# A change to a kernel

A Trainium2 kernel in raw Bass. Each change is traced through the code before it is run; then its result is given, and at the end why.

## The inputs

From the reference program:

~~~python
D_MODEL = 1024
BATCH = 1
SEQ = 512
DEPTH = 2
CHUNK = 64
Q_BLOCK = 128
EPS = 1e-6
MLA_HEADS = 6
MLA_Q_RANK = 256
MLA_KV_RANK = 128
MLA_NOPE = 64
MLA_ROPE = 32
MLA_V = 64
ROPE_THETA = 10000.0
DIFF_HEADS = 6
DIFF_QK = 32
DIFF_V = 2 * DIFF_QK
CH_HEADS = 4
CH_HD = 64
CH_LEFT = 8
CH_BAND = (CH_LEFT + 1) * CHUNK
REL_MAX = 256
N_REL = REL_MAX + CHUNK
MLA_WIDTH = MLA_HEADS * MLA_V
DIFF_WIDTH = DIFF_HEADS * DIFF_V
CH_WIDTH = CH_HEADS * CH_HD
MIX_WIDTH = MLA_WIDTH + DIFF_WIDTH + CH_WIDTH
IN_MLA = MLA_Q_RANK + MLA_KV_RANK + MLA_ROPE
IN_DIFF = 2 * DIFF_HEADS * 2 * DIFF_QK + DIFF_HEADS * DIFF_V
IN_CH = 3 * CH_WIDTH
IN_WIDTH = IN_MLA + IN_DIFF + IN_CH
D_FF = 2816
CONV_W = 3
HEAD_DIM = 64
ROT_DIM = HEAD_DIM // 4
ROPE_THETA_2 = 500000.0
A_Q_HEADS = 8
A_KV_HEADS = 2
A_WINDOW = 128
B_GROUPS = ((128, 1), (512, 4), (2048, 16))
N_B_GROUPS = 3
B_HEADS_PER_GROUP = 4
D_FF_2 = 4 * D_MODEL
PLE_DIM = 256
N_BRANCHES = 2
LN_EPS = 1e-5
B_W = B_HEADS * HEAD_DIM
def setup_inputs(seed=0):
    out = dict(first_inputs(seed))
    for name, value in second_inputs(seed + 1).items():
        if name != "x":
            out[name + "_2"] = value
    return out
def setup_inputs(seed=0):
    import zlib
    import numpy as np
    out = dict(_drawn_inputs(seed))
    spreads = {}
    factors = {'attn_norm': 3.848,
     'mla_q_norm': 8.0,
     'mla_kv_norm': 5.795,
     'diff_norm': 24.944,
     'mla_out_norm': 23.451,
     'chunk_out_norm': 26.044,
     'ffn_norm': 7.211,
     'ffn_conv_b': 6.729,
     'final_norm': 82.061,
     'b_gate_2': 114.825,
     'a_sink_2': 200.0,
     'b_ple_gate_2': 5.865}
    for name, (base, spread) in spreads.items():
        noise = np.random.default_rng([zlib.crc32(name.encode()), seed]).standard_normal(out[name].shape)
        drawn = base * np.exp(spread * noise) if base else spread * noise
        out[name] = __import__('jax').numpy.asarray(drawn.astype(out[name].dtype))
    for name, factor in factors.items():
        out[name] = (out[name] * factor).astype(out[name].dtype)
    return out
~~~

## The kernel

This version passes the check below. Parts that the changes do not touch are left out, as marked.

~~~python
import math
from contextlib import ExitStack
import numpy as np
import concourse.bass as bass
from concourse import mybir
F32 = mybir.dt.float32
F32R = mybir.dt.float32r
I32 = mybir.dt.int32
U8 = mybir.dt.uint8
ALU = mybir.AluOpType
ACT = mybir.ActivationFunctionType
AX = mybir.AxisListType
P = 128
S = 512
NTB = S // P
D = 1024
NC_ = D // P
L = 2
# ... lines 19 to 25 left out
CH_H, CH_HD, CHUNK, REL_MAX = 4, 64, 64, 256
# ... lines 27 to 38 left out
_COLS = [("attn_norm", 8, L), ("ffn_norm", 8, L), ("q_norm", 2, L), ("kv_norm", 1, L), ("mla_out", 3, L),
         ("diff_norm", 3, L), ("ch_out", 2, L), ("conv", 4 * 44, L), ("final", 8, 1), ("lam", 128, L),
         ("b_gate", 16, L), ("b_ple", 8, L), ("ln1_g", 8, L), ("ln1_b", 8, L), ("ln2_g", 8, L), ("ln2_b", 8, L),
         ("sink", 8, L)]
# ... lines 43 to 45 left out
    for _i in range(_l):
        COL[_n, _i] = _at
        _at += _w
N_ALL = _at
# ... lines 50 to 57 stand in the diff
ITEM_AT = {24: "Q0", 25: "K0", 26: "Q1", 27: "V0", 28: "V1", 29: "Q2", 30: "Q3", 31: "K1", 32: "Q4", 33: "Q5", 34: "K2",
           35: "V2", 36: "V3"}
TILES_1 = 4 + len(ORDER_1) + 8 + 2 * FF1_C + 8 * len(FF1_GROUPS)
def tile_1(l, name):
# ... lines 62 to 64 left out
BANK = []
for _n, _ring in ([(4, (0, 1, 2, 3)), (len(ORDER_1), (2, 3)), (8 + 2 * FF1_C + 8 * len(FF1_GROUPS), (0, 1, 2, 3))] * L
                  + [(5, (0, 1, 2, 3)), (12 + 2 * NC_, (2, 3)), (2 * NC_ + 8 + 16 * FF2_GROUPS + 16, (0, 1, 2, 3))] * L):
    BANK += [_ring[_i % len(_ring)] for _i in range(_n)]
USE = [BANK[:_i].count(BANK[_i]) for _i in range(len(BANK))]
class Seq:
# ... lines 71 to 77 stand in the diff
    at = [k * its // (4 * n_tiles) for k in range(4 * n_tiles)]
    return [at.count(it) for it in range(its)], at[3::4]
class Task:
    def __init__(self, maps, n, kind, scale, vs, base, oc, qb, first, last, **more):
        self.maps, self.n, self.kind, self.scale, self.vs = maps, n, kind, scale, vs
        self.base, self.oc, self.qb, self.first, self.last = base, oc, qb, first, last
        self.more = more
def build(nc, xt, weights, cols, k1, k2, relb, pos_row, pos_col, pt, out):
    ctx = ExitStack()
    with ctx:
        sem = lambda n: ctx.enter_context(nc.semaphore(n))
# ... lines 89 to 107 left out
        sq = [place(f"sq{i}", [P, S], F32, take(KB2)) for i in range(4)]
        rx = place("rx", [P, S], F32, take(KB2))
        tmp = [place(f"tmp{i}", [P, S], F32, take(KB2)) for i in range(3)]
# ... lines 111 to 116 left out
        bias = place("bias", [P, CH_H, S], F32, tab_at)
# ... lines 118 to 120 left out
        kc2 = place("kc2", [P, N_K2 + N_ALL - N_COLS], F32, tab_at)
# ... lines 122 to 126 left out
        own = start + size - own_at
# ... lines 128 to 174 left out
        O2m = carve(v2_at, own_at + own)
        ohi = O2m("ohi", [P, 6, S], F32R)
        olo = O2m("olo", [P, 6, S], F32R)
        gate_s += [place(f"gate_t{i}", [P, S], F32, own_at + i * KB2) for i in range(2)]
        gate_s += [O2m(f"gate_o{i}", [P, S]) for i in range(4)]
        assert len(gate_s) == 2 * NC_
        O2p = carve(own_at, own_at + own)
# ... lines 182 to 193 stand in the diff
        rinv = lambda k: rinvs[:, k:k + 1]
        esk = lambda s: small[:, 64 + s % 16:65 + s % 16]
        var = small[:, 80:112].rearrange("p (t w) -> p t w", w=8)
        sdv = small[:, 112:144].rearrange("p (t w) -> p t w", w=8)
        rst = small[:, 144:176].rearrange("p (t w) -> p t w", w=8)
# ... lines 199 to 203 left out
        fac = small[:, 240:272]
        rstx = small[:, 288:292]
        ident = kc1[:, K1["ident"]:K1["ident"] + P]
        ones = kc1[:, K1["ones"]:K1["ones"] + 1]
# ... lines 208 to 213 stand in the diff
            c = COL[name, layer] + j
            if c < N_COLS:
                return col[:, c:c + 1]
            c += N_K2 - N_COLS
            return kc2[:, c:c + 1]
# ... lines 219 to 223 left out
        d_free = [sem(f"d_free{i}") for i in range(4)]
        v_free = sem("v_free")
        x_in = [sem(f"x_in{c}") for c in range(NC_)]
        out_done = sem("out_done")
# ... lines 228 to 234 stand in the diff
        sq_ready = sem("sq_ready")
        sq_used = sem("sq_used")
        sum_done = sem("sum_done")
        x_summed = sem("x_summed")
        mean_ready = sem("mean_ready")
        row_rooted = sem("row_rooted")
# ... lines 241 to 243 left out
        rs_ready = sem("rs_ready")
# ... lines 245 to 249 left out
        bc_ready = sem("bc_ready")
# ... lines 251 to 323 left out
        def tasks_2(l):
            ts = []
            for h in range(A_QH):
                for qb in range(NTB):
# ... lines 328 to 331 left out
                    ts.append(Task([(stack[4 + h % 2][:, qb * P:(qb + 1) * P],
                                     stack[2 * kv][:, k0 * P:k1_ * P], stack[2 * kv + 1][:, k0 * P:k1_ * P])], n, "sink", HD ** -0.5, [v2[:, kb, kv * 64:kv * 64 + 64] for kb in range(k0, k1_)],
                                   0, None, qb, False, False, out=ao[h // 2][:, qb, 64 * (h % 2):64 * (h % 2) + 64], at=len(ts) + 1, stacked=48 * l + 5 + h,
                                   add=kc2[:, K2["wa"] + off:K2["wa"] + off + n], sink=pcol("sink", l, h)))
            for g in range(B_G):
                for h in range(B_HG):
                    for qb in range(NTB):
# ... lines 339 to 344 left out
                        ts.append(Task([(stack[4 + h % 2][:, qb * P:(qb + 1) * P], stack[2 * (h % 2)][:, k0 * P:k1_ * P],
# ... lines 346 to 348 left out
                                       add=kc2[:, at:at + n], m=md[:, qb, 0, g, h:h + 1], d=md[:, qb, 1, g, h:h + 1], g=g,
# ... lines 350 to 441 left out
        def _(pe):
# ... lines 443 to 460 left out
            def dense(n, src, nk, need=None, between=None):
                if need is not None and n > 1:
                    for j in range(2):
                        pe.wait_ge(w_split, q.unit + j + 1)
                        if USE[q.tile + j]:
                            pe.wait_ge(d_free[BANK[q.tile + j]], USE[q.tile + j])
                    for kc in range(nk):
                        if between and kc == between[0]:
                            between[1]()
                        pe.wait_ge(lo_ready, need + kc + 1)
                        w = slice(kc * P, (kc + 1) * P)
                        for j in range(2):
                            slot = (q.unit + j) % 4
                            last = product(ps[:, BANK[q.tile + j], :], (whi[slot][:, w], wlo[slot][:, w]),
                                           (src[0][:, kc, :], src[1][:, kc, :]), kc == 0, kc == nk - 1, None)
                            if kc == nk - 1:
                                last.then_inc(w_used, 1)
                    q.unit += 2
                    q.tile += 2
                    n -= 2
                    need = None
                u0, t0 = q.unit, q.tile
                kcs = list(range(nk))
                def four(i, js):
                    for j in js:
                        free = USE[t0 + j]
                        tile((u0 + j) % 4, BANK[t0 + j], 0, P, P, src, kcs, need, i * 4 + (u0 + j + 1),
                             (i + free) if t0 >= 4 else (free if free else None)).then_inc(w_used, 1)
                if n >= 6:
                    with pe.Fori(0, n // 4) as i:
                        four(i, range(4))
                    for j in range(n // 4 * 4, n):
                        four(0, [j])
                else:
                    four(0, range(n))
                q.unit += n
                q.tile += n
# ... lines 498 to 504 left out
            def sums():
# ... lines 506 to 508 left out
            def first_sums():
                bank = BANK[q.tile]
# ... lines 511 to 593 left out
                        for tile_n in t.more.get("after", ()):
# ... lines 595 to 667 left out
            def keep_busy(n, rows):
                for _ in range(n):
                    nc.tensor.matmul(ps[:, 2, :], ident, rows, start=True, stop=True)
            pe.wait_ge(par_in, 48)
            keep_busy(3, kc1[:, 0:S])
            for l in range(L):
                a, b = in_buf[l], 1 - in_buf[l]
                A, B = (hi[a], lo[a]), (hi[b], lo[b])
                need = q.chunk
# ... lines 677 to 685 left out
                def item(name):
                    kind, j = name[0], int(name[1])
                    unit = {"Q": j // 3, "K": 2, "V": 2}[kind]
                    slot, bank, free = (q.unit + unit) % 4, BANK[q.tile], USE[q.tile]
# ... lines 690 to 704 left out
                def fill(it):
                    bank = BANK[q.tile]
                    if QUARTERS.get(it):
                        quarters(QUARTERS[it], A)
                    elif it == AT_STATS:
                        pe.wait_ge(d_free[bank], USE[q.tile])
                        pe.wait_ge(sq_ready, q.sq + 3)
# ... lines 712 to 716 left out
                        last.then_inc(sq_used, 3)
                        q.sq += 3
                        q.tile += 1
                    elif it == AT_SPREAD:
                        pe.wait_ge(rs_ready, q.norm + 1)
                        for w in range(2):
                            pe.wait_ge(d_free[BANK[q.tile + w]], USE[q.tile + w])
                            last = spread(BANK[q.tile + w], wide(w))
                        last.then_inc(bc_ready, 1)
# ... lines 726 to 739 left out
                need = q.chunk
                q.chunk += NC_
                dense(8, A, NC_, need, (4, turn_last))
                need = q.chunk
                q.chunk += NC_
                for i, g in enumerate(FF1_GROUPS):
                    if i == 0:
                        dense(2, B, NC_, need)
                        input_norm()
                        dense(1, B, NC_)
                        input_spread()
                        dense(2 * g - 3, B, NC_)
                    else:
                        dense(2 * g, B, NC_)
                    fneed = q.chunk
# ... lines 755 to 761 stand in the diff
                    last = nc.tensor.matmul(ps[:, 5, tb:tb + 1], root_row[:, tb * P:(tb + 1) * P], ones[0:1, :],
                                            start=True, stop=True)
                last.then_inc(sum_done, 1)
                pe.wait_ge(rs_ready, q.norm + 1)
                spread(4, wide(0)).then_inc(bc_ready, 1)
                q.norm += 1
                keep_busy(2, kc2[:, K2["cos"]:K2["cos"] + S])
            pe.wait_ge(r_ready, q.bca)
            pe.wait_ge(aux_in, 32 + 16 * L)
            pe.wait_ge(sq_used, q.sq + NC_ - 1)
            nc.tensor.matmul(ps[0:1, 4, :], one_avg, rx[:, :], start=True, stop=False)
            q.sq += NC_
            pe.wait_ge(sq_ready, q.sq)
            nc.tensor.matmul(ps[0:1, 4, :], one_avg, sq[(q.sq - 1) % 4][:, :], start=False, stop=True).then_inc(sq_used, 1)
# ... lines 776 to 792 stand in the diff
                q.chunk += NC_
                dense(5, A, NC_, need)
                values(4, 2, 384, A, need, natural)
                values(4, 2, 512, A, need, by4)
                all_read()
                attention(l, TASKS["2", l], slots_2, lambda it: quarters(FILL[it], A) if it < len(FILL) else None)
# ... lines 799 to 821 left out
                for pair in range(2):
                    bank = ps[:, OT_BANK[4 + pair], :]
                    if pair:
                        pe.wait_ge(lo_ready, oneed + 1)
                    for g in range(B_G):
                        pe.wait_ge(ob_scaled, 6 * l + 3 * pair + g + 1)
                        for tb in range(NTB):
                            last = nc.tensor.matmul(bank[:, tb * P:(tb + 1) * P] if g == 0 else bank[:, tb:S:4],
                                                    bo[2 * g + pair][:, tb, :], ident, start=(g == 0 and tb == 0),
                                                    stop=(g == B_G - 1 and tb == NTB - 1))
                    last.then_inc(o_turned, 1)
                quarters(4 * N_COMBINE, A)
                q.chunk += 6
                pe.wait_ge(lo_ready, oneed + 6)
                for c in range(NC_):
                    tile(q.unit % 4, BANK[q.tile], 0, P, P, M, range(4), None, q.unit + 1, USE[q.tile]).then_inc(part_done, 1)
                    q.tile += 1
                    tile(q.unit % 4, BANK[q.tile], 4 * P, P, P, M, (4, 5), None, q.unit + 1, USE[q.tile]).then_inc(w_used, 1)
                    q.tile += 1
# ... lines 841 to 865 stand in the diff
            q = Seq()
            V = nc.vector
            step = [0]
            def link(ins):
                step[0] += 1
                ins.then_inc(dve_step, 1)
                dve.wait_ge(dve_step, step[0])
            def tile_ready(last=True):
                if last:
                    dve.wait_ge(w_used, q.unit + 1)
                    q.unit += 1
                else:
                    dve.wait_ge(part_done, q.part + 1)
                    q.part += 1
            def free():
                b = d_free[BANK[q.tile]]
                q.tile += 1
                return b
            def low(src, dst, i):
                dve.wait_ge(hi_ready, q.chunk + 1)
                V.tensor_tensor(dst[1][:, i, :], src, dst[0][:, i, :].bitcast(F32), ALU.subtract).then_inc(lo_ready, 1)
                q.chunk += 1
            def produce(n, val, dst, at=0, where=None):
                where = where or (lambda i, k: tmp[k % 2][:, :])
                v0 = q.val
                for i in range(n + 1):
                    if i < n:
                        if i >= 2:
                            dve.wait_ge(lo_ready, q.chunk)
# ... lines 895 to 898 left out
            def add_square(c, n=NC_):
                q.sq += 1
                dve.wait_ge(sq_ready, q.sq)
                to, so_far = (rx[:, :] if n < NC_ - 1 or c == n - 1 else acc), (rx[:, :] if n < NC_ - 1 else acc)
                if c == 1:
                    V.tensor_tensor(to, sq[(q.sq - 2) % 4][:, :], sq[(q.sq - 1) % 4][:, :], ALU.add).then_inc(sq_used, 2)
                elif c > 1:
                    dve.wait_ge(sq_used, q.sq - 1)
                    V.tensor_tensor(to, so_far, sq[(q.sq - 1) % 4][:, :], ALU.add).then_inc(sq_used, 1)
            def add_x(c):
                if 0 < c < NC_ - 1:
                    if c > 1:
                        dve.wait_ge(x_summed, q.mu)
                    V.tensor_tensor(rx[:, :] if c == NC_ - 2 else acc, x[:, 0, :] if c == 1 else acc, x[:, c, :],
                                    ALU.add).then_inc(x_summed, 1)
                    q.mu += 1
# ... lines 915 to 997 left out
                        V.tensor_tensor_reduce(out=slots(it)[0][it % 4][:, 0:t.n], in0=ps[:, S_BANK[s % 3], 0:t.n], in1=t.more["add"],
                                               scale=-t.scale, scalar=3.0e38, op0=ALU.add, op1=ALU.min,
                                               accum_out=m_ap).then_inc(s_free, 1)
                        if t.kind == "sink":
                            dve.wait_ge(s_free, s + 1)
                            V.tensor_scalar(m_ap, t.more["sink"], -1.0, m_ap, ALU.mult, ALU.min).then_inc(ngm_ready, 1)
# ... lines 1004 to 1079 left out
            for l in range(L):
                a, b = in_buf[l], 1 - in_buf[l]
                A, B = (hi[a], lo[a]), (hi[b], lo[b])
# ... lines 1083 to 1124 left out
                def side(it):
# ... lines 1126 to 1145 left out
                    if it == AT_STATS + 1:
                        q.sq += 3
                        dve.wait_ge(sq_used, q.sq)
                        sums = ps[:, bank_of("stats"), 0:8].rearrange("p (t w) -> p t w", w=2)
# ... lines 1150 to 1210 left out
                V.tensor_scalar(fac[:, 28:32], ss[:, 48:52], 1.0 / 256, EPS, ALU.mult, ALU.add).then_inc(var_ready, 1)
                low_turned(0)
                q.sd += 1
                dve.wait_ge(sd_ready, q.sd)
                V.reciprocal(fac[:, 28:32], fac[:, 28:32]).then_inc(fac_ready, 1)
# ... lines 1216 to 1227 left out
                for g in FF1_GROUPS:
                    for c in range(g):
                        fc = ff + c
                        cw = lambda tap, j: pcol("conv", l, tap * 44 + j)
                        for k in range(2):
                            tile_ready()
                            scaled(hb[k][:, 2:S + 2], BANK[q.tile]).then_inc(free(), 1)
                        for k in range(2):
                            q.aux += 1
                            dve.wait_ge(act_step, q.aux)
# ... lines 1238 to 1240 left out
                            V.scalar_tensor_tensor(out=cv[k], in0=hb[k][:, 0:S], scalar=cw(0, j), in1=cv[k],
                                                   op0=ALU.mult, op1=ALU.add).then_inc(tab_ready, 1)
                        q.aux += 1
                        dve.wait_ge(act_step, q.aux)
                        o = fv[q.val % 2]
                        dve.wait_ge(lo_ready, q.chunk - 1)
                        V.tensor_tensor(o, gt[:, :], cv[0], ALU.mult).then_inc(val_ready, 1)
# ... lines 1248 to 1251 left out
            def factor_from_row():
                q.sums += 1
                dve.wait_ge(sum_done, q.sums)
                V.reciprocal(rst[:, :, 0], ps[:, 5, 0:4]).then_inc(rs_ready, 1)
                q.norm += 1
                dve.wait_ge(bc_ready, q.norm)
            q.sq += 1
            factor_from_row()
            produce(NC_, lambda c, o: V.scalar_tensor_tensor(out=o, in0=x[:, c, :], scalar=pcol("final", 0, c), in1=ps[:, 4, :],
                                                             op0=ALU.mult, op1=ALU.mult),
# ... lines 1262 to 1276 stand in the diff
                        if i >= 2:
# ... lines 1278 to 1283 stand in the diff
                    if i and not last:
                        dve.wait_ge(hi_ready, q.chunk + 1)
# ... lines 1286 to 1291 stand in the diff
            dve.wait_ge(aux_in, 32 + 16 * L)
            for l in range(L):
                def rope_tile(dst, r):
                    tile_ready()
                    bank = BANK[q.tile]
                    dve.wait_ge(rope_done, q.rope)
                    q.rope += 1
                    link(V.tensor_tensor(tmp[0][:, :], ps[:, bank, :], sin2, ALU.mult))
                    V.tensor_tensor(tmp[2][:, :], ps[:, bank, :], cos2, ALU.mult).then_inc(free(), 1)
                    link(V.stream_shuffle(tmp[1][:, :], tmp[0][:, :], swap8))
# ... lines 1302 to 1305 left out
                    V.tensor_tensor(to, a_, b_, ALU.add).then_inc(rope_done, 1)
                def stack_low(src, high, low, r, n_high):
                    dve.wait_ge(stack_hi, n_high)
                    to = (low, low) if low is not None else (high,)
                    for dst, rows in zip(to, (other(r), r)):
                        V.tensor_tensor(dst[rows, :], src[r, :], high[r, :].bitcast(F32), ALU.subtract).then_inc(stack_lo, 1)
# ... lines 1312 to 1321 left out
                def dilated(it):
# ... lines 1323 to 1330 left out
                    if 2 <= n < A_QH + 12 and it % 4 in (0, 1):
                        parts, r, ropes, need = head_2(l, n)
# ... lines 1333 to 1347 left out
                V.tensor_tensor(by_g(e_w), by_g(ws[:, :, 0, :, :]), low_m.to_broadcast([P, 8, 4, 3]),
                                ALU.subtract).then_inc(wexp_in, 1)
# ... lines 1350 to 1355 left out
                for pair in range(2):
                    for g in range(B_G):
# ... lines 1358 to 1360 left out
                        V.tensor_tensor(o4, o4, f.to_broadcast([P, NTB, 2, 64]), ALU.mult).then_inc(ob_scaled, 1)
                for c in range(1, 6):
                    low(ob(c), (ohi, olo), c)
                for c in range(NC_):
                    dve.wait_ge(lo_ready, q.chunk - 1)
                    o = tmp[q.val % 2]
                    for k in range(2):
                        dve.wait_ge(gate_ready, 2 * NC_ * l + 2 * c + k + 1)
                        tile_ready(last=(k == 1))
                        V.tensor_tensor((o, tmp[2])[k][:, :], gate_s[2 * c + k][:, :], ps[:, BANK[q.tile], :],
                                        ALU.mult).then_inc(free(), 1)
                    for k in (2, 1):
                        dve.wait_ge(d_free[BANK[q.tile - k]], USE[q.tile - k] + 1)
                    V.tensor_tensor(o[:, :], o[:, :], tmp[2][:, :], ALU.add).then_inc(val_ready, 1)
                    q.val += 1
                    low(o[:, :], B, c)
                for c in range(NC_):
# ... lines 1378 to 1387 stand in the diff
                        dve.wait_ge(relu_done, 8 * (FF2_GROUPS * l + g) + c + 1)
                        V.scalar_tensor_tensor(out=o, in0=ps[:, bank, :], scalar=0.0, in1=sq[c % 4][:, :],
                                               op0=ALU.max, op1=ALU.mult).then_inc(free(), 1)
                        dve.wait_ge(d_free[bank], USE[q.tile - 1] + 1)
                        low(o, B, c)
                    for c in range(NC_):
# ... lines 1394 to 1416 stand in the diff
            q = Seq()
            A_ = nc.scalar.activation
            act.dma_start(kc1[:, :], k1).then_inc(par_in, 16)
# ... lines 1420 to 1423 left out
            def high(src, dst, i, **kw):
                A_(dst[0][:, i, :], src, ACT.Identity if kw else ACT.Copy, **kw).then_inc(hi_ready, 1)
# ... lines 1426 to 1431 left out
            def square(src):
                if q.sq >= 4:
                    act.wait_ge(sq_used, q.sq - 3)
                A_(sq[q.sq % 4][:, :], src, ACT.Square).then_inc(sq_ready, 1)
                q.sq += 1
            def x_written(c):
                t = q.tile - NC_ + c
                act.wait_ge(d_free[BANK[t]], USE[t] + 1)
            def prep(gain, dst, ready=True):
                for c in range(NC_):
# ... lines 1442 to 1445 left out
                    A_(dst[0][:, c, :], x[:, c, :], ACT.Copy, scale=gain(c)).then_inc(hi_ready, 1)
                for c in range(NC_):
                    square(x[:, c, :])
            def root(n_cols):
# ... lines 1450 to 1458 stand in the diff
                    q.unit += 1
                else:
                    act.wait_ge(part_done, q.part + 1)
                    q.part += 1
            def free():
                b = d_free[BANK[q.tile]]
                q.tile += 1
                return b
            def take_values(dst, n_units, n, at, scale=None):
                q.unit += n_units
                act.wait_ge(w_used, q.unit)
                for tb in range(NTB):
                    kw = {"scale": rstx[:, tb:tb + 1]} if scale else {}
                    A_(dst[:, tb, at:at + n], ps[:, 4 + tb, 0:n], ACT.Copy, **kw).then_inc(v_free, 1)
            def attention_1(ts, slots, side):
                n = len(ts)
                for it in range(n + 3):
                    if it < n:
                        t, pb = ts[it], slots(it)[0]
                        for m in range(len(t.maps)):
# ... lines 1479 to 1481 left out
                            A_(p_ap, p_ap, ACT.Exp, bias=ngm(s), scale=-1.0, accum_out=rsum(s)).then_inc(exp_done, 1)
                            q.s += 1
                    if 0 <= it - 2 < n:
# ... lines 1485 to 1488 left out
                        A_(slots(i)[1][t.id % 2][:, 0:t.n], ps[:, TO_BANK[i % 3], 0:t.n], ACT.Copy).then_inc(pt_ready, 1)
                    side(it)
            def attention(ts, slots, side):
                n = len(ts)
                for it in range(n + 3):
                    if it < n:
                        t, s = ts[it], ts[it].s0
                        act.wait_ge(s_free, s + 1)
                        if t.kind == "sink":
                            q.sink += 1
                            act.wait_ge(ngm_ready, q.sink)
                            A_(esk(s), t.more["sink"], ACT.Exp, bias=ngm(s))
                        p_ap = slots(it)[0][it % 4][:, 0:t.n]
                        A_(p_ap, p_ap, ACT.Exp, bias=t.more.get("m", ngm(s)), scale=-1.0,
                           accum_out=t.more.get("d", rsum(s))).then_inc(exp_done, 1)
# ... lines 1504 to 1518 left out
            for l in range(L):
                a, b = in_buf[l], 1 - in_buf[l]
                A, B = (hi[a], lo[a]), (hi[b], lo[b])
# ... lines 1522 to 1546 left out
                def side(it):
# ... lines 1548 to 1566 left out
                    elif it - 1 in ITEM_AT:
                        name = ITEM_AT[it - 1]
                        kind, j, bank = name[0], int(name[1]), bank_of(name)
# ... lines 1570 to 1580 left out
                    elif it == AT_FACTOR:
                        q.var += 1
                        act.wait_ge(var_ready, q.var)
                        A_(fac[:, 0:28], fac[:, 0:28], ACT.Sqrt).then_inc(sd_ready, 1)
                    if it in (AT_KR + 2, 28):
                        if it == AT_KR + 2:
                            act.wait_ge(rope_done, l + 1)
                        for h in ((0, 1), (2, 3, 4, 5))[it == 28]:
                            A_(mk[b][h][64:128, :], kr[64:128, :], ACT.Copy).then_inc(kcopy, 1)
# ... lines 1590 to 1593 left out
                if l + 1 < L:
                    act.dma_start(bias[:, :, :], relb[l + 1]).then_inc(aux_in, 16)
                else:
                    act.dma_start(kc2[:, :], k2).then_inc(aux_in, 16)
                for b_ in (2, 3):
                    act.wait_ge(d_free[b_], q.freed(b_))
                q.var += 1
                act.wait_ge(var_ready, q.var)
                A_(fac[:, 28:32], fac[:, 28:32], ACT.Sqrt).then_inc(sd_ready, 1)
                gains = ([pcol("diff_norm", l, i) for i in range(3)] + [pcol("mla_out", l, i) for i in range(3)]
                         + [pcol("ch_out", l, i) for i in range(2)])
                for c in range(NC_):
                    q.chunks += 1
                    act.wait_ge(chunk_turned, q.chunks)
                    A_(A[0][:, c, :], ps[:, C_BANK[c % 4], :], ACT.Copy, scale=gains[c]).then_inc(hi_ready, 1)
# ... lines 1609 to 1613 left out
                act.wait_ge(bc_ready, q.norm)
                A_(rx[:, :], ps[:, 4, :], ACT.Copy).then_inc(r_ready, 1)
                ff = 0
                for g in FF1_GROUPS:
                    for c in range(g):
                        fc = ff + c
                        for k in range(2):
                            j = fc + 22 * k
                            act.wait_ge(d_free[BANK[q.tile]], USE[q.tile] + 1)
                            q.tile += 1
                            q.unit += 1
                            A_(cv[k], hb[k][:, 2:S + 2], ACT.Identity, bias=pcol("conv", l, 3 * 44 + j),
                               scale=pcol("conv", l, 2 * 44 + j)).then_inc(act_step, 1)
                        tabs += 2
                        act.wait_ge(tab_ready, tabs)
                        A_(gt[:, :], cv[1], ACT.Silu).then_inc(act_step, 1)
                        split_high(1, A, c, where=lambda i, k: fv[k % 2])
                    ff += g
                    q.tile += 8
                    q.unit += 8
            for c in range(NC_):
# ... lines 1635 to 1651 stand in the diff
                    src = tmp[(q.val - 1) % 2][:, :]
                    if not last:
                        high(src, A, c, bias=pcol(b_, l, c))
                    A_(x[:, c, :], src, ACT.Identity, bias=pcol(b_, l, c)).then_inc(o_done if last else x_back, 1)
            for l in range(L):
                q.tile += 5
                q.unit += 5
                act.wait_ge(rope_done, L + 17 * l + 5)
                def stack_high(src, high, low, r):
                    for rows in (r, other(r)) if low is not None else (r,):
                        A_(high[rows, :], src[r, :], ACT.Copy).then_inc(stack_hi, 1)
# ... lines 1663 to 1669 left out
                def gate(j):
                    tile_ready()
                    A_(gate_s[j][:, :], ps[:, BANK[q.tile], :], ACT.Identity,
                       bias=pcol("b_gate", l, 8 * (j % 2) + j // 2)).then_inc(free(), 1)
# ... lines 1674 to 1693 left out
                A_(e_all, e_all, ACT.Exp, scale=-1.0).then_inc(wexp, 1)
# ... lines 1695 to 1702 left out
                for b in (2, 3):
                    act.wait_ge(d_free[b], q.freed(b))
                for c in range(NC_):
                    for k in range(2):
                        gs = gate_s[2 * c + k]
                        A_(gs[:, :], gs[:, :], ACT.Sigmoid).then_inc(gate_ready, 1)
                    q.tile += 2
                    q.unit += 1
                    q.part += 1
# ... lines 1712 to 1720 stand in the diff
                        act.wait_ge(d_free[BANK[q.tile]], USE[q.tile] + 1)
                        q.tile += 1
# ... lines 1723 to 1741 stand in the diff
    def unit(*parts):
        u = np.zeros((P, UNIT), np.float32)
        at = 0
        for w in parts:
            k = w.shape[0] // P
            v = w.reshape(k, P, w.shape[1]).transpose(1, 0, 2).reshape(P, -1)
            u[:, at:at + v.shape[1]] = v
            at += v.shape[1]
        units.append(u)
# ... lines 1751 to 1791 left out
    for l in range(L):
# ... lines 1793 to 1804 left out
            unit(a["w_branch_a_2"][l][:, m], a["w_branch_b_2"][l][:, m])
        full(a["w_out_2"][l])
        for g in range(FF2_GROUPS):
# ... lines 1808 to 1815 stand in the diff
    cols = np.zeros((P, N_ALL), np.float32)
    def put(name, l, v):
        n = v.size // P
        cols[:, COL[name, l]:COL[name, l] + n] = v.reshape(n, P).T
    for l in range(L):
        for name, key in (("attn_norm", "attn_norm"), ("ffn_norm", "ffn_norm"), ("q_norm", "mla_q_norm"),
                          ("kv_norm", "mla_kv_norm"), ("mla_out", "mla_out_norm"), ("diff_norm", "diff_norm"),
                          ("ch_out", "chunk_out_norm"), ("b_gate", "b_gate_2"), ("b_ple", "b_ple_gate_2"),
# ... lines 1824 to 1830 left out
def constants():
# ... lines 1832 to 1845 left out
    k2 = np.zeros((P, N_K2), np.float32)
    c3 = np.arange(384)[None] - P
    k2[:, K2["wa"]:K2["wa"] + 384] = np.where(abs(p - c3) > 128, NEG, 0.0)
    k2[:, K2["w0"]:K2["w0"] + 384] = np.where(abs(p - c3) > 64, NEG, 0.0)
    c1 = np.arange(P)[None]
    k2[:, K2["w1"]:K2["w1"] + P] = np.where(abs(p - c1) > 64, NEG, 0.0)
    k2[:, K2["w2"]:K2["w2"] + P] = np.where((p - c1) % (B_DIL[2] // B_RES[2]) != 0, NEG, 0.0)
    inv = np.float32(500000.0) ** (-np.arange(0, 16, 2, dtype=np.float32) / np.float32(16))
    ang = (np.arange(S, dtype=np.float32)[:, None] * inv[None]).astype(np.float32)
    cos, sin = np.cos(ang.astype(np.float64)).T, np.sin(ang.astype(np.float64)).T
    k2[:, K2["cos"]:K2["cos"] + S] = 1
    for b in (0, 64):
# ... lines 1858 to 1863 stand in the diff
        k2[:, K2["own"] + r * P:K2["own"] + (r + 1) * P] = (c1 // 4 == p % 32) & (c1 % 4 == r)
    return k1, k2
def kernel(**inputs):
# ... lines 1867 to 1869 left out
    k1, k2 = constants()
# ... lines 1871 to 1889 left out
~~~

## The check

Each version is built for the chip and then run in the instruction-level simulator with its race detector on. The run must end, and the outputs must be finite and agree with the reference within bounds. A version can fail by a data race, a semaphore race, a deadlock, NaN or inf, wrong values, a read of memory that it has not written, or a refusal by the build. The simulator fills memory that was never written with NaN and refuses most reads of bytes that still belong to an earlier tile. The race detector takes semaphore waits and drains, with what follows from them, as order. Queue order serves between TensorE's matmuls and transposes, except in the row-tile case below; on another engine it does not order a compute instruction's write after an earlier compute instruction's read, whatever the distance. It also counts as data races, when nothing orders them, two engines on one PSUM bank and 32-partition quadrant, reads included; two matmuls from different row tiles of one tiling mode into one bank and quadrant; and two Pool instructions in which different Q7 cores both read or both write the same 16 partitions, the cores being counted from each operand's start partition. A wait on an engine's compute instruction covers its earlier compute instructions. Most reads of SBUF or PSUM bytes last written under another tensor's name are refused, padding included.

## Change 1, to the kernel above

~~~diff
--- before.py
+++ after.py
@@ -50,8 +50,8 @@
 N_COLS = COL["b_gate", 0]
 K1 = dict(mask=0, ident=512, halves=640, ones=642, inv=643, sign=644, qs=645)
 N_K1 = 648
-K2 = dict(wa=0, w0=384, w1=768, w2=896, cos=1024, sin=1536, own=2048, avg=2560, eps=2561)
-N_K2 = 2563
+K2 = dict(wa=0, w0=384, w1=768, w2=896, cos=1024, sin=1536, own=2048, avg=2560, eps=2561, avg0=2563)
+N_K2 = 2564
 ORDER_1 = ["cq0", "ck0", "cc0", "cc1", "cc2", "dq1", "stats", "dk1", "kr", "sp0", "sp1", "dq2", "dk2", "cq1", "ck1",
            "Q0", "K0", "Q1", "V0", "V1", "Q2", "Q3", "K1", "Q4", "Q5", "K2", "V2", "V3"]
 FULL = ["cq0", "ck0", "cc0", "cc1", "cc2", "dq1", "dk1", "kr", "dq2", "dk2", "cq1", "ck1"]
@@ -71,7 +71,7 @@
     def __init__(self):
         self.unit = self.tile = self.part = self.vgrp = self.chunk = self.val = self.sq = self.norm = 0
         self.s = self.task = self.o = self.x = self.rope = self.kcopy = self.bca = self.bcd = self.mu = 0
-        self.sink = self.on = self.chunks = self.root = self.mean = self.back = self.sd = self.var = self.sums = self.aux = self.quarter = self.pair = 0
+        self.sink = self.on = self.chunks = self.root = self.mean = self.back = self.sd = self.var = self.sums = self.aux = self.quarter = self.pair = self.ln = self.sig = 0
     def freed(self, bank):
         return BANK[:self.tile].count(bank)
 def pieces(n_tiles, its):
@@ -182,12 +182,13 @@
         praw = O2p("praw", [P, 2, S])
         phi = O2p("phi", [P, 2, S], F32R)
         plo = O2p("plo", [P, 2, S], F32R)
+        pes = [O2p(f"pes{i}", [P, S]) for i in range(NC_)]
         ps = ctx.enter_context(nc.psum_tensor("ps", [P, 8, 512], F32))
         S_BANK, TO_BANK, C_BANK = (4, 5, 6), (7, 0, 1), (4, 5, 6, 7)
         MD_BANK, W_BANK, OT_BANK = 4, 5, (6, 7, 0, 1, 4, 6)
         cv = [ps[:, 4 + i, :] for i in range(2)]
         fv = [ps[:, 6 + i, :] for i in range(2)]
-        acc = ps[:, 7, :]
+        acc, acc_sq, shift_by, mean_of = ps[:, 7, :], ps[:, 5, :], ps[:, 6, :], ps[:, 7, :]
         ngm = lambda s: small[:, 16 + s % 16:17 + s % 16]
         rsum = lambda s: small[:, 32 + s % 16:33 + s % 16]
         rinv2 = lambda s: small[:, 48 + s % 16:49 + s % 16]
@@ -208,6 +209,7 @@
         halves = kc1[:, K1["halves"]:K1["halves"] + 2]
         one_avg = kc2[:, K2["avg"]:K2["avg"] + 1]
         avg = one_avg.to_broadcast([P, P])
+        avg_first = kc2[:, K2["avg0"]:K2["avg0"] + 1].to_broadcast([P, P])
         eps_of = lambda k: kc2[0:1, K2["eps"] + k:K2["eps"] + k + 1]
         root_row = tmp[2][0:1, :]
         def pcol(name, layer, j):
@@ -228,7 +230,12 @@
         par_in = sem("par_in")
         pos_in = sem("pos_in")
         aux_in = sem("aux_in")
-        x_ready = sem("x_ready")
+        shift_ready = sem("shift_ready")
+        x_shifted = sem("x_shifted")
+        x_centered = sem("x_centered")
+        row_squared = sem("row_squared")
+        row_var = sem("row_var")
+        sig_ready = sem("sig_ready")
         val_ready = sem("val_ready")
         hi_ready = sem("hi_ready")
         lo_ready = sem("lo_ready")
@@ -755,7 +762,6 @@
                     q.chunk += g
                     dense(8, A, g, fneed)
             def factor_from_row():
-                keep_busy(2, kc2[:, K2["cos"]:K2["cos"] + S])
                 q.root += 1
                 pe.wait_ge(row_rooted, q.root)
                 for tb in range(NTB):
@@ -776,17 +782,21 @@
             factor_from_row()
             A, B = (hi[0], lo[0]), (hi[1], lo[1])
             M = (ohi, olo)
-            def layer_norm(x_sem, x_count):
+            def first_mean(t):
+                pe.wait_ge(d_free[BANK[t]], USE[t] + 1)
+                nc.tensor.matmul(shift_by, avg_first, x[:, 0, :], start=True, stop=True).then_inc(shift_ready, 1)
+            def layer_norm():
                 q.mu += NC_ - 2
                 pe.wait_ge(x_summed, q.mu)
-                nc.tensor.matmul(ps[:, 6, :], avg, rx[:, :], start=True, stop=False)
-                pe.wait_ge(x_sem, x_count)
-                nc.tensor.matmul(ps[:, 6, :], avg, x[:, NC_ - 1, :], start=False, stop=True).then_inc(mean_ready, 1)
-                for c in range(NC_):
-                    q.sq += 1
-                    pe.wait_ge(sq_ready, q.sq)
-                    nc.tensor.matmul(ps[0:1, 4, :], one_avg, sq[(q.sq - 1) % 4][:, :], start=(c == 0),
-                                     stop=(c == NC_ - 1)).then_inc(sq_used, 1)
+                nc.tensor.matmul(mean_of, avg, rx[:, :], start=True, stop=False)
+                q.sq += NC_
+                pe.wait_ge(sq_used, q.sq - 1)
+                nc.tensor.matmul(ps[0:1, 4, :], one_avg, tmp[2][:, :], start=True, stop=False)
+                q.x += NC_
+                pe.wait_ge(x_shifted, q.x)
+                nc.tensor.matmul(mean_of, avg, x[:, NC_ - 1, :], start=False, stop=True).then_inc(mean_ready, 1)
+                pe.wait_ge(sq_ready, q.sq)
+                nc.tensor.matmul(ps[0:1, 4, :], one_avg, sq[(q.sq - 1) % 4][:, :], start=False, stop=True).then_inc(sq_used, 1)
                 factor_from_row()
             for l in range(L):
                 need = q.chunk
@@ -841,25 +851,33 @@
                     q.unit += 1
                 need = q.chunk
                 q.chunk += NC_
-                dense(8, B, NC_, need)
-                layer_norm(d_free[BANK[q.tile - 1]], USE[q.tile - 1] + 1)
+                dense(3, B, NC_, need)
+                first_mean(q.tile - 3)
+                dense(5, B, NC_)
+                layer_norm()
                 need = q.chunk
                 q.chunk += NC_
                 for g in range(FF2_GROUPS):
+                    if g == 1:
+                        pneed = q.chunk
+                        q.chunk += 2
                     dense(8, A, NC_, need)
                     fneed = q.chunk
                     q.chunk += 8
                     dense(8, B, NC_, fneed)
-                pneed = q.chunk
-                q.chunk += 2
                 for r in range(2):
-                    dense(4, A, NC_)
                     for j in range(4):
                         tile(q.unit % 4, BANK[q.tile], j * P, 4 * P, P, (phi, plo), (0, 1), pneed, q.unit + 1,
                              USE[q.tile]).then_inc(w_used if j == 3 else part_done, 1)
                         q.tile += 1
                     q.unit += 1
-                layer_norm(x_ready, 3 * NC_ * l + 2 * NC_)
+                    if r:
+                        dense(4, A, NC_)
+                    else:
+                        dense(2, A, NC_)
+                        first_mean(q.tile - 2)
+                        dense(2, A, NC_)
+                layer_norm()
             assert q.unit == N_UNITS, (q.unit, N_UNITS)
         @block.vector
         def _(dve):
@@ -1262,15 +1280,46 @@
                     (hi[0], lo[0]), where=lambda i, k: x[:, i, :])
             A, B = (hi[0], lo[0]), (hi[1], lo[1])
             cos2, sin2 = kc2[:, K2["cos"]:K2["cos"] + S], kc2[:, K2["sin"]:K2["sin"] + S]
+            def shifted(c):
+                if c == 0:
+                    q.ln += 1
+                    dve.wait_ge(shift_ready, q.ln)
+                V.tensor_tensor(x[:, c, :], x[:, c, :], shift_by, ALU.subtract).then_inc(x_shifted, 1)
+                q.x += 1
+                if c < NC_ - 1:
+                    dve.wait_ge(x_shifted, q.x)
+                    add_x(c)
+                    q.sq += 1
+                    dve.wait_ge(sq_ready, q.sq)
+                    if c == 1:
+                        V.tensor_tensor(acc_sq, sq[(q.sq - 2) % 4][:, :], sq[(q.sq - 1) % 4][:, :], ALU.add).then_inc(sq_used, 2)
+                    elif c > 1:
+                        dve.wait_ge(sq_used, q.sq - 1)
+                        V.tensor_tensor(tmp[2][:, :] if c == NC_ - 2 else acc_sq, acc_sq, sq[(q.sq - 1) % 4][:, :],
+                                        ALU.add).then_inc(sq_used, 1)
             def layer_norm(l, which, last):
                 g_, b_ = f"ln{which}_g", f"ln{which}_b"
+                q.sq += 1
                 q.mean += 1
+                x0 = NC_ * (q.mean - 1)
+                def center(c):
+                    if c == NC_ - 1:
+                        dve.wait_ge(sq_ready, q.sq)
+                    V.tensor_tensor(x[:, c, :], x[:, c, :], mean_of, ALU.subtract).then_inc(x_centered, 1)
                 dve.wait_ge(mean_ready, q.mean)
-                for c in range(NC_):
-                    V.tensor_tensor(x[:, c, :], x[:, c, :], ps[:, 6, :], ALU.subtract).then_inc(x_ready, 1)
-                    q.x += 1
-                q.sq += NC_
-                factor_from_row()
+                center(0)
+                dve.wait_ge(row_squared, q.mean)
+                dve.wait_ge(sq_used, q.sq)
+                V.tensor_tensor(rx[0:1, :], ps[0:1, 4, :], rx[0:1, :], ALU.subtract).then_inc(row_var, 1)
+                for c in (1, 2):
+                    center(c)
+                q.sums += 1
+                dve.wait_ge(sum_done, q.sums)
+                V.reciprocal(rst[:, :, 0], ps[:, 5, 0:4]).then_inc(rs_ready, 1)
+                q.norm += 1
+                for c in (3, 4):
+                    center(c)
+                dve.wait_ge(bc_ready, q.norm)
                 v0 = q.val
                 for i in range(NC_ + 1):
                     if i < NC_:
@@ -1278,6 +1327,7 @@
                             dve.wait_ge(*((o_done, i - 1) if last else (lo_ready, q.chunk)))
                             if not last:
                                 dve.wait_ge(x_back, q.back + i - 1)
+                        dve.wait_ge(x_centered, x0 + i + 1)
                         V.scalar_tensor_tensor(out=tmp[(v0 + i) % 2][:, :], in0=x[:, i, :], scalar=pcol(g_, l, i),
                                                in1=ps[:, 4, :], op0=ALU.mult, op1=ALU.mult).then_inc(val_ready, 1)
                         q.val += 1
@@ -1286,6 +1336,8 @@
                         V.scalar_tensor_tensor(out=A[1][:, i - 1, :], in0=tmp[(v0 + i - 1) % 2][:, :], scalar=pcol(b_, l, i - 1),
                                                in1=A[0][:, i - 1, :].bitcast(F32), op0=ALU.add, op1=ALU.subtract).then_inc(lo_ready, 1)
                         q.chunk += 1
+                    if i + 5 < NC_:
+                        center(i + 5)
                 if not last:
                     q.back += NC_
                     dve.wait_ge(x_back, q.back)
@@ -1378,10 +1430,16 @@
                     tile_ready()
                     V.scalar_tensor_tensor(out=x[:, c, :], in0=x[:, c, :], scalar=ALPHA, in1=ps[:, BANK[q.tile], :],
                                            op0=ALU.mult, op1=ALU.add).then_inc(free(), 1)
-                    dve.wait_ge(d_free[BANK[q.tile - 1]], USE[q.tile - 1] + 1)
-                    add_x(c)
+                    for k in {0: (), 1: (), 2: (0, 1, 2)}.get(c, (c,)):
+                        t = q.tile - 1 - c + k
+                        dve.wait_ge(d_free[BANK[t]], USE[t] + 1)
+                        shifted(k)
                 layer_norm(l, 1, False)
                 for g in range(FF2_GROUPS):
+                    if g == 1:
+                        dve.wait_ge(aux_in, 32 + 16 * (L + 1) + 16 * l)
+                        for c in range(2):
+                            low(praw[:, c, :], (phi, plo), c)
                     for c in range(8):
                         tile_ready()
                         o, bank = fv[c % 2], BANK[q.tile]
@@ -1394,23 +1452,20 @@
                         tile_ready()
                         V.scalar_tensor_tensor(out=x[:, c, :], in0=x[:, c, :], scalar=ALPHA if g == 0 else 1.0,
                                                in1=ps[:, BANK[q.tile], :], op0=ALU.mult, op1=ALU.add).then_inc(free(), 1)
-                dve.wait_ge(aux_in, 32 + 16 * (L + 1) + 16 * l)
-                for c in range(2):
-                    low(praw[:, c, :], (phi, plo), c)
                 for r in range(2):
                     q.tile += 4
-                    q.unit += 4
+                    q.unit += 1
+                    q.part += 3
                     for j in range(4):
-                        dve.wait_ge(d_free[BANK[q.tile - 4]], USE[q.tile - 4] + 1)
-                        tile_ready(last=(j == 3))
-                        bank = BANK[q.tile]
-                        dve.wait_ge(x_ready, q.x)
-                        V.tensor_tensor(cv[0], sq[j][:, :], ps[:, bank, :], ALU.mult).then_inc(free(), 1)
-                        dve.wait_ge(d_free[bank], USE[q.tile - 1] + 1)
-                        V.tensor_tensor(x[:, 4 * r + j, :], x[:, 4 * r + j, :], cv[0], ALU.add).then_inc(x_ready, 1)
-                        q.x += 1
-                        dve.wait_ge(x_ready, q.x)
-                        add_x(4 * r + j)
+                        c, t, bank = 4 * r + j, q.tile, BANK[q.tile]
+                        q.sig += 1
+                        dve.wait_ge(sig_ready, q.sig)
+                        link(V.tensor_tensor(ps[:, bank, :], ps[:, bank, :], pes[c][:, :], ALU.mult))
+                        V.tensor_tensor(x[:, c, :], x[:, c, :], ps[:, bank, :], ALU.add).then_inc(free(), 1)
+                        q.unit += 1
+                        for k in {0: (), 1: (0, 1)}.get(c, (c,)):
+                            dve.wait_ge(d_free[BANK[t - c + k if c == 1 else t]], USE[t - c + k if c == 1 else t] + 1)
+                            shifted(k)
                 layer_norm(l, 2, l == L - 1)
         @block.scalar
         def _(act):
@@ -1450,9 +1505,8 @@
                 q.var += 1
                 act.wait_ge(var_ready, q.var)
                 A_(sdv[:, :, 0:n_cols], var[:, :, 0:n_cols], ACT.Sqrt).then_inc(sd_ready, 1)
-            def row_root(k):
-                act.wait_ge(sq_used, q.sq)
-                A_(root_row, ps[0:1, 4, :], ACT.Sqrt, bias=eps_of(k)).then_inc(row_rooted, 1)
+            def row_root(k, row):
+                A_(root_row, row, ACT.Sqrt, bias=eps_of(k)).then_inc(row_rooted, 1)
             def tile_ready(last=True):
                 if last:
                     act.wait_ge(w_used, q.unit + 1)
@@ -1635,17 +1689,22 @@
                 x_written(c)
                 square(x[:, c, :])
             act.wait_ge(aux_in, 32 + 16 * L)
-            row_root(0)
+            act.wait_ge(sq_used, q.sq)
+            row_root(0, ps[0:1, 4, :])
             q.norm += 1
             split_high(NC_, (hi[0], lo[0]), where=lambda i, k: x[:, i, :])
             A, B = (hi[0], lo[0]), (hi[1], lo[1])
+            def square_shifted(c):
+                q.x += 1
+                act.wait_ge(x_shifted, q.x)
+                square(x[:, c, :])
             def layer_norm(l, which, last):
                 b_ = f"ln{which}_b"
-                for c in range(NC_):
-                    q.x += 1
-                    act.wait_ge(x_ready, q.x)
-                    square(x[:, c, :])
-                row_root(1)
+                q.mean += 1
+                act.wait_ge(mean_ready, q.mean)
+                A_(rx[0:1, :], ps[0:1, 7, :], ACT.Square).then_inc(row_squared, 1)
+                act.wait_ge(row_var, q.mean)
+                row_root(1, rx[0:1, :])
                 for c in range(NC_):
                     q.val += 1
                     act.wait_ge(val_ready, q.val)
@@ -1712,9 +1771,15 @@
                     split_high(1, B, c)
                 q.tile += 8
                 q.unit += 8
+                for c in range(NC_):
+                    square_shifted(c)
                 layer_norm(l, 1, False)
                 act.dma_start(praw[:, :, :], pt[l]).then_inc(aux_in, 16)
                 for g in range(FF2_GROUPS):
+                    if g == 1:
+                        act.wait_ge(aux_in, 32 + 16 * (L + 1) + 16 * l)
+                        for c in range(2):
+                            high(praw[:, c, :], (phi, plo), c)
                     for c in range(8):
                         tile_ready()
                         A_(sq[c % 4][:, :], ps[:, BANK[q.tile], :], ACT.Relu).then_inc(relu_done, 1)
@@ -1723,19 +1788,17 @@
                         high(fv[c % 2], B, c)
                     q.tile += 8
                     q.unit += 8
-                act.wait_ge(aux_in, 32 + 16 * (L + 1) + 16 * l)
-                for c in range(2):
-                    high(praw[:, c, :], (phi, plo), c)
                 for r in range(2):
                     for j in range(4):
+                        tile_ready(last=(j == 3))
+                        A_(pes[4 * r + j][:, :], ps[:, BANK[q.tile], :], ACT.Copy).then_inc(free(), 1)
+                    for j in range(4):
+                        c, bank = 4 * r + j, ps[:, BANK[q.tile], :]
                         tile_ready()
-                        if r:
-                            act.wait_ge(x_ready, q.x + j + 1)
-                        A_(sq[j][:, :], ps[:, BANK[q.tile], :], ACT.Sigmoid, bias=pcol("b_ple", l, 4 * r + j)).then_inc(free(), 1)
-                    q.tile += 4
-                    q.unit += 1
-                    q.part += 3
-                q.x += NC_
+                        A_(bank, bank, ACT.Sigmoid, bias=pcol("b_ple", l, c)).then_inc(sig_ready, 1)
+                        q.tile += 1
+                        for k in {0: (), 1: (0, 1)}.get(c, (c,)):
+                            square_shifted(k)
                 layer_norm(l, 2, l == L - 1)
 def weight_stream(a):
     units = []
@@ -1808,8 +1871,8 @@
             full(a["w_up_2"][l][:, g * D:(g + 1) * D])
             full(a["w_down_2"][l][g * D:(g + 1) * D])
         for r in range(2):
+            unit(a["w_ple_2"][l][:, r * 512:(r + 1) * 512])
             full(a["w_ple_gate_2"][l][:, r * 512:(r + 1) * 512])
-            unit(a["w_ple_2"][l][:, r * 512:(r + 1) * 512])
     assert len(units) == N_UNITS, (len(units), N_UNITS)
     return np.stack(units)
 def parameter_columns(a):
@@ -1858,6 +1921,7 @@
         k2[b:b + 16, K2["cos"]:K2["cos"] + S] = np.concatenate([cos, cos])
         k2[b:b + 16, K2["sin"]:K2["sin"] + S] = np.concatenate([sin, -sin])
     k2[:, K2["avg"]] = 1.0 / D
+    k2[:, K2["avg0"]] = 1.0 / P
     k2[:, K2["eps"]] = EPS
     k2[:, K2["eps"] + 1] = LN_EPS
     for r in range(B_RES[1]):
~~~

### Trace

1. Hunks in order.
- `K2` gains `avg0=2563`; `N_K2` 2564.
- `Seq` gains `ln`, `sig`.
- `pes[0..7]` carved by `O2p` after `plo`.
- `acc`, `mean_of` bank 7; `acc_sq` bank 5; `shift_by` bank 6.
- `avg_first` column.
- `x_ready` replaced by six semaphores.
- One `keep_busy` dropped.
- PE `first_mean` (bank 6); `layer_norm` writes banks 7, 4, reads `rx`, `tmp[2]`.
- PE `dense(8)` becomes 3+5; `pneed` moves to g=1; ple tiles precede gate tiles.
- DVE `shifted`, `center`, `row_var`, `x_centered` wait.
- DVE residual and gate loops call `shifted`; `low(praw)` moves.
- ACT `row_root(k,row)`, `square_shifted`, Square of bank 7, `pes` copies, in-place Sigmoid.
- Weight order; `avg0` constant.

2. Shift counters, first norm. PE `first_mean(q.tile - 3)` waits `d_free` of tile t0, the DVE write of `x[:,0]`, then writes bank 6. DVE calls `shifted(0,1,2)` at c=2, then 3..7, each after the `d_free` wait of its own write. `shifted(0)` waits `shift_ready`, so the PE read of `x[:,0]` precedes the in-place subtract. `x_shifted` gains 8 per norm on DVE; ACT and PE count 8. With base s=`q.sq`: c=1 adds 2, c=2..6 add 1, giving `sq_used`=s+7, which PE awaits (`q.sq - 1`); PE's last matmul makes s+8. `x_summed` gains 6. The counts agree.

3. Deadlock in the first norm? `dense(5)` runs tiles t0+3..t0+7; t0+4 needs tile t0 freed, t0+5 needs t0+1, both freed before DVE waits on `shift_ready`. ACT `square` number 4 waits `sq_used >= s+1`, reached at `shifted(1)`. The chain advances.

4. Bank 7: does the PE write of `mean_of` follow DVE's `acc`? `add_x(6)` reads `acc`, writes `rx`, increments `x_summed` to 6, which PE awaits. ACT's Square reads `ps[0:1, 7, :]` after `mean_ready`.

5. Bank 7 after `mean_ready`. DVE: `dve.wait_ge(mean_ready, q.mean)`, `center(0)`, and only then `dve.wait_ge(row_squared, q.mean)`. `center(0)` is `V.tensor_tensor(x[:, 0, :], x[:, 0, :], mean_of, ...)` and reads bank 7 on partitions 0-127. ACT: `act.wait_ge(mean_ready, q.mean)` then `A_(rx[0:1, :], ps[0:1, 7, :], ACT.Square)`, which reads bank 7, quadrant 0. Is either read ordered after the other? `center` waits only when `c == NC_ - 1`. DVE's earlier waits in this norm are on `sq_ready` up to s+7, `shift_ready`, `d_free`, `w_used` and `mean_ready`; none comes from an ACT instruction at or after the Square. ACT's earlier waits are `x_shifted` up to 8, `sq_used` up to s+4 and `mean_ready`; its first wait on anything after `center(0)` is `row_var`, which follows the Square. ACT never waits `x_centered`. Both reads are released by the same increment. The Trainium skill, "PSUM — Partial Sum Buffer", states that a ScalarE read and a VectorE read on one bank and quadrant collide, and the check counts such reads. This is a data race at l=0, first norm, whatever the timing.

6. Anything earlier? Bank 6 is in `OT_BANK` (index 0 and 5) and is read there by DVE `low(ob(c))` and ACT. `first_mean` comes after `pe.wait_ge(lo_ready, oneed + 6)`, and each `low` waited `hi_ready`, so those reads precede it. Bank 5 `acc_sq`: the last earlier use (`W_BANK`, score banks) lies in omitted lines; DVE writes it after waits on `w_used` of the output projection. `tmp[2]` at `shifted(6)`: its last read is the gate add that increments `val_ready`; `low` waits `hi_ready` from ACT's `split_high`, whose waits are left out. Bank 4 matmul at `start=True`: some of its earlier readers sit in the omitted combine code. No printed line shows an earlier race.

7. `rx` row. PE reads `rx` in the first `mean_of` matmul; ACT writes `rx[0:1]` after `mean_ready`, which covers it. DVE reads it after `row_squared` and bank 4 after `sq_used >= s+8`. ACT reads `rx` after `row_var`, and writes `root_row` (in `tmp[2]`) after PE's read, through `sq_used` then `row_var`. PE writes bank 5 after `row_rooted`; `spread(4)` follows `rs_ready`. Each of these has its wait.

8. In-place hazards on `x`. `center(0..6)`: ACT's squares are covered by `sq_ready` s+1..s+7, `add_x` reads by PE's `x_summed` wait then `mean_ready`. `center(7)` waits `sq_ready >= s+8`. `center(1..7)` follow `row_squared`, so only `center(0)` meets ACT on bank 7. The normalising instruction waits `x_centered >= x0+i+1`; centres run 0,1,2,3,4, then 5,6,7 at i=0,1,2, ahead of need.

9. Bank 7 reuse as `fv[1]`: DVE writes it after `dve.wait_ge(x_back, q.back)`, which follows the i=7 normalisation and so `x_centered` 8. Bank 6 as `fv[0]` follows `x_shifted` 8 through ACT and PE.

10. Second norm. Ple tiles are copied into `pes[c]` by ACT before its Sigmoid, and DVE reads after `sig_ready`; the ACT order rests on a wait covering earlier instructions. At r=0, `first_mean(q.tile - 2)` waits the freeing of gate tile 0, which DVE does after `sig_ready` 1; `shifted(0)` runs at c=1, `t - c + k` giving gate tiles 0 and 1. ACT at c=1 waits `x_shifted` after signalling `sig_ready` 2, so no cycle forms. DVE units: 1+4 per r, tiles 4+4, matching PE. In-place DVE product has one PSUM input. `dense(2, A, NC_)` with `need=None` takes the `four` path. The same `center(0)` conflict repeats here.

11. Moved `praw` split: `pneed` is taken at the start of g=1 on PE and DVE alike; ACT increments `hi_ready` at the same point. The `pes` space adds 8 × 2 KiB = 16 KiB inside `own`, whose size is left out, so the total cannot be formed. `shifted`'s `acc_sq` update has one PSUM input; writes to PSUM are fp32.

12. Arithmetic: variance is E[(x−s)²] − mean², with s the mean of chunk 0; `avg0` = 1/128 is set on the host. The values would be right.

13. Weighing. The unordered ACT and DVE reads of bank 7, quadrant 0, in step 5 are present on every schedule and first arise in the first layer norm of part two. A space refusal for `pes` cannot be judged from printed lines and ranks below. The forecast is a data race by PSUM bank conflict.

Verdict before the run: it fails with a data race (chance of passing: 5 in 100).

### Result

The version failed with a data race.

~~~text
PsumBankConflict: PSUM bank conflict (core 0): Activation READ(ps) and the earlier DVE READ(ps) both use PSUM bank 7, partitions 0-31, and nothing orders them: the earlier instruction is DVE instruction #2216 and engine Activation is only synchronized with DVE instructions through #2215.
Prior Instruction I-19380 : DVE TensorTensor wait:S[mean_ready]>=1 out=[dt.float32@x_49_set:[[4096, 128], [1, 512]]] in=[dt.float32@x_49_set:[[4096, 128], [1, 512]], dt.float32@ps_set+3584:[[4096, 128], [1, 512]]] op=AluOpType.subtract  update:S[x_centered]++1
Current Instruction I-23466 : ACT Activation wait:S[mean_ready]>=1 out=[dt.float32@rx_70_set:[[512, 1], [1, 512]]] in=[dt.float32@ps_set+3584:[[4096, 1], [1, 512]], 0, 1, 0] func=ActivationFunctionType.Square  update:S[row_squared]++1
~~~

## Trying a fix

Step 5 found it: DVE #2216, I-19380, is `center(0)`, reading `mean_of` at offset 3584 (bank 7); ACT I-23466 is the Square of `ps[0:1, 7, :]`. Both wait only `mean_ready`>=1. One read must wait for the other: `center(0)` belongs after the existing `row_squared` wait.

~~~diff
--- before.py
+++ after.py
@@ -1308,6 +1308,6 @@
                     V.tensor_tensor(x[:, c, :], x[:, c, :], mean_of, ALU.subtract).then_inc(x_centered, 1)
                 dve.wait_ge(mean_ready, q.mean)
+                dve.wait_ge(row_squared, q.mean)
                 center(0)
-                dve.wait_ge(row_squared, q.mean)
                 dve.wait_ge(sq_used, q.sq)
                 V.tensor_tensor(rx[0:1, :], ps[0:1, 4, :], rx[0:1, :], ALU.subtract).then_inc(row_var, 1)
~~~

With the swap, every `center` follows ACT's Square in both norms of each layer. No count changes, and no cycle arises, since the Square needs only `mean_ready`, which PE signals without any `center`. The build has already accepted the space for `pes`. The remaining risk is a second fault that this early stop hid, in the gate section with `pes`, the moved `praw` split or reused banks; the printed waits there look complete. Chance of passing: 82 in 100.

The patched version passed the check.

The pass confirms that `center(0)` behind `row_squared` removes the bank 7 conflict in both norms, and that no other fault follows in the simulator; the patched version was not run on a chip. It cures the fault with only the order needed. What it gives up is the overlap of `center(0)` with the Square; `center(1)` and `center(2)` still stand between `row_var` and the `sum_done` wait.

## Why change 1 failed

The deciding rule is that two engines may not touch one PSUM bank and 32-partition quadrant unordered, reads included. The check states it, and the Trainium skill, "PSUM — Partial Sum Buffer", agrees. Before the change the mean stood in bank 6 and no such Square existed.

A chip would be harmed where the reads overlap: that page reports `PSUM_COLLISION` and mostly wrong data for a ScalarE read against a VectorE read. Both reads are released by the same `mean_ready` increment and nothing keeps them apart; this version was not run on a chip, so an overlap there is not shown.

The trace in hindsight. The forecast was right, and step 5 decided it. Step 5's list of DVE's earlier waits is incomplete: it leaves out `x_shifted`, `x_summed` and `sq_used` in `shifted` and `add_x`, but DVE itself makes the increments awaited there, so the conclusion stands. Step 6 rested on left-out lines: "read there by DVE `low(ob(c))` and ACT" is a guess, since `ob` is not printed, and some of the earlier uses of banks 4 and 5 were unseen. The run met no race before this one, and the patched version met none there either. Step 11's space doubt over `pes` is settled, because the version was built. The repeat in the second norm (step 10) comes from the same `layer_norm` lines, so the one swap mends it too. The pass of the patched version also supports the counts of step 2 and the arithmetic of step 12.

To carry over. When a change lets two engines wait on the same semaphore for a PSUM result, list each bank and quadrant that they then read or write. Where they share one, check that waits, direct or through another engine, put one access after the other's completion. The check counts a one-partition read against its whole quadrant.
